# A change to a kernel

A Trainium2 kernel in raw Bass. Each change is traced through the code before it is run; then its result is given, and at the end why.

## The inputs

From the reference program:

~~~python
D_MODEL = 1024
BATCH = 1
SEQ = 256
DEPTH = 2
NSA_HEADS = 8
NSA_GROUPS = 2
NSA_HPG = NSA_HEADS // NSA_GROUPS
NSA_DK = 64
NSA_DV = 64
CMP_BLOCK = 32
CMP_STRIDE = 16
SLC_BLOCK = 64
N_SELECT = 16
WINDOW = 512
MLA_HEADS = 8
MLA_NOPE = 64
MLA_ROPE = 32
MLA_V = 64
MLA_Q_RANK = 384
MLA_KV_RANK = 256
ROPE_THETA = 10000.0
D_FF = 2816
N_MOD = 9
Q_BLOCK = 128
NORM_EPS = 1e-6
IN_SPLITS = (
    NSA_HEADS * NSA_DK,
    NSA_GROUPS * NSA_DK,
    NSA_GROUPS * NSA_DV,
    NSA_GROUPS * NSA_DK,
    NSA_GROUPS * NSA_DV,
    NSA_GROUPS * NSA_DK,
    NSA_GROUPS * NSA_DV,
    3 * NSA_HEADS,
    MLA_Q_RANK,
    MLA_KV_RANK,
    MLA_ROPE,
    2 * D_MODEL,
)
IN_TOTAL = sum(IN_SPLITS)
N_MIXERS = 2
N_A_LAYERS = (DEPTH + 1) // 2
N_B_LAYERS = DEPTH // 2
RMS_EPS = 1e-6
LRU_WIDTH = D_MODEL
LRU_HEADS = 4
LRU_BLOCK = LRU_WIDTH // LRU_HEADS
CONV_WIDTH = 4
LRU_C = 8.0
RWKV_HEAD = 64
RWKV_HEADS = D_MODEL // RWKV_HEAD
DECAY_LORA = 64
AAA_LORA = 64
GATE_LORA = 128
def setup_inputs(seed=0):
    out = dict(first_inputs(seed))
    for name, value in second_inputs(seed + 1).items():
        if name != "x":
            out[name + "_2"] = value
    return out
def setup_inputs(seed=0):
    import zlib
    import numpy as np
    out = dict(_drawn_inputs(seed))
    spreads = {}
    factors = {'cmpk_pe': 3.374,
     'mla_q_norm': 8.0,
     'mla_kv_norm': 5.332,
     'a_conv_b_2': 2.81,
     'a_gate_b_2': 8.0,
     'b_w1_2': 8.0,
     'b_w2_2': 8.0,
     'b_a0_2': 2.907,
     'b_a1_2': 2.999,
     'b_a2_2': 3.08,
     'b_gn_b_2': 33.685,
     'a_b_in_2': 3.126,
     'b_gn_g_2': 2.667}
    for name, (base, spread) in spreads.items():
        noise = np.random.default_rng([zlib.crc32(name.encode()), seed]).standard_normal(out[name].shape)
        drawn = base * np.exp(spread * noise) if base else spread * noise
        out[name] = __import__('jax').numpy.asarray(drawn.astype(out[name].dtype))
    for name, factor in factors.items():
        out[name] = (out[name] * factor).astype(out[name].dtype)
    return out
~~~

## The kernel

This version passes the check below. Parts that the changes do not touch are left out, as marked.

~~~python
import numpy as np
import concourse.bass as bass
from concourse import mybir
from contextlib import ExitStack
F32 = mybir.dt.float32
F32R = mybir.dt.float32r
ALU = mybir.AluOpType
ACT = mybir.ActivationFunctionType
AX = mybir.AxisListType
P = 128
D = 1024
S = 256
KD = D // P
QT = S // P
# ... lines 15 to 20 left out
HPG = HEADS // GROUPS
DK = 64
CMP_BLOCK, CMP_STRIDE = 32, 16
NCMP = S // CMP_STRIDE - CMP_BLOCK // CMP_STRIDE + 1
NOPE, ROPE = 64, 32
QH = NOPE + ROPE
QRANK, KVRANK = 384, 256
KQ, KKV = QRANK // P, KVRANK // P
# ... lines 29 to 32 left out
TOKW = 2 * 128 + 3 * HEADS + ROPE
LRU_HEADS, LRU_BLOCK = 4, 256
CONV = 4
RH, RN = 16, 64
CH = 64
NCH = S // CH
# ... lines 39 to 43 left out
E_HALF = float(np.exp(-0.5))
HEAP = 112 * 256
# ... lines 46 to 50 left out
LAG = 2
# ... lines 52 to 90 left out
def packed(parts):
    at, n = {}, 0
    for k, w in parts:
        at[k] = (n, n + w)
# ... lines 95 to 102 left out
VEC_COLS = [("b_ada", DEPTH * NMOD * KD), ("final_norm", KD),
# ... lines 104 to 107 left out
VEC_AT, VEC_W = packed(VEC_COLS)
# ... lines 109 to 116 left out
        return self.both[:, i]
    def __iter__(self):
        return iter((self.both[:, 0], self.both[:, 1]))
# ... lines 120 to 126 stand in the diff
        self.counts, self.events, self.sems = {}, {}, {}
        self.fixed = False
        self.taken = 0
# ... lines 130 to 133 left out
    def did(self, name, key, also=(), by=1):
        kind = "bank_filled" if name.endswith("_raw") else SHARED.get(name, name)
        self.counts[kind] = self.counts.get(kind, 0) + by
        for event in ((name, key), *also):
            assert event not in self.events, event
            self.events[event] = (kind, self.counts[kind], self.taken)
        return self.sem(kind), by
    def of(self, name, key):
        if self.seen is None:
            return self.sem("first_writing"), 1
        sem, count, taken = self.seen[(name, key)]
        if (name, key) in self.events:
            taken = self.events[(name, key)][2]
        if not self.fixed:
            self.taken = max(self.taken, taken)
        return self.sem(sem), count
def program(nc, dram, out, seen, stream):
    ctx = ExitStack()
    with ctx:
        led = Ledger(nc, ctx, seen)
        did, of = led.did, led.of
# ... lines 155 to 176 left out
        xn = sb("xn_t", [P, KD, S])
# ... lines 178 to 181 left out
        vecs = sb("vecs", [P, VEC_W])
# ... lines 183 to 190 left out
        w_end = sb("w_end", [P, KD, NCH])
# ... lines 192 to 204 left out
        def parts(name, *starts, n=KD):
# ... lines 206 to 228 left out
        bank = ctx.enter_context(nc.psum_tensor("banks", [P, 8, 512], F32))
# ... lines 230 to 241 left out
        slot = [tall() for _ in range(HEAP // (KD * S))]
        def slots(a, n, off=0):
            return heap[:, a * KD * S + off:a * KD * S + off + n]
# ... lines 245 to 258 left out
        up2 = slots(9, KD * S).rearrange("p (a m t) -> p a m t", m=2, t=S)
        def by_head(i, n=1):
            return slots(i, n * KD * S).rearrange("p (q h m t) -> p q h m t", q=QT, h=RH, m=n)
        ar = slots(1, 2 * KD * S).rearrange("p (m k t) -> p m k t", m=2, k=KD)
        bt, kt_, v_t, g_t, bonus = slot[3:8]
        spare = nc.alloc_sbuf_tensor_at("spare", [P, KD * S], F32, offset=free_at)
# ... lines 265 to 269 left out
        lak, lrk = by_units(spare[:, :]), by_head(5)[:, :, :, 0, :]
        xit, xi, mi = by_head(1)[:, :, :, 0, :], by_head(3)[:, :, :, 0, :], by_head(4)[:, :, :, 0, :]
        yi = by_units(spare[:, :])
        by_chunk = lambda i: slots(i, KD * S).rearrange("p (c k t) -> p c k t", c=NCH, k=KD)
# ... lines 274 to 284 stand in the diff
        def sum_tile(n, what, f):
            if what == SUM_A:
                return (sq if isinstance(n, int) else t_sq)[:, f, :]
            at = min(f, 1) + (f - 1) % 3 * (f > 0)
# ... lines 289 to 307 left out
        def vec(name, i=0, n=1):
            a = VEC_AT[name][0]
            return vecs[:, a + i:a + i + n]
        def ln(i, j):
            return lambda k: vec("ln", (i * 6 + j) * KD + k)
# ... lines 313 to 317 left out
        def cols(b, w=S, at=0):
            return bank[:, b, at:at + w]
# ... lines 320 to 340 left out
        held = {}
# ... lines 342 to 358 left out
        def _(pe):
# ... lines 360 to 389 left out
            def mm(o, w, r, first, last):
                return nc.tensor.matmul(o, w, r, start=first, stop=last)
            def hold(b, n):
                refill(b)
                for _ in range(n):
                    mm(cols(b, P), ident, ident, True, True)
# ... lines 396 to 454 left out
            def spread_two(n, n2):
                for m, which, b in ((n, RSTD, 6), (n2, RSTD_X, 7)):
                    if m is not None:
# ... lines 458 to 460 left out
                        for t in range(QT):
                            mn = mm(cols(b, P, t * P), mix_stat[:, which, t:t + 1].broadcast_to((P, P)), ident,
                                    True, True)
# ... lines 464 to 470 stand in the diff
                for k in range(KD):
                    mn = mm3(cols(b), w, k, [part[:, k, :] for part in x], k == 0, k == KD - 1)
                mn.then_inc(*did(*done, also=used))
                readers[b] = readers_of
                held[done] = b
# ... lines 476 to 504 left out
            def project_all(items, x, ready, ada=None):
                project_first(items[:FIRST], x, ready)
                for n, (name, i, done, readers_of) in enumerate(items[FIRST:]):
                    ada_step(ada, n)
                    project(name, i, x, done, readers_of)
# ... lines 510 to 538 left out
            def ffn(s, l, which, norm, next_norm):
                spread(norm)
                def items(f):
                    return [(which + "_gate", l * KF + f, ("gate_raw", (s, f)), [("gate_up", (s, f))],
                             pair_bank(2 * f)),
                            (which + "_up", l * KF + f, ("up_raw", (s, f)), [("gate_up", (s, f))],
                             pair_bank(2 * f + 1))]
# ... lines 546 to 910 left out
            def mlp(i):
                items = [("m_w_up", i * KF2 + f, ("up2_raw", (i, f)), [("up2", (i, f // 2))], pair_bank(f))
                         for f in range(KF2)]
                project_wide_first(items[:FIRST], xn_hl, ("normed_lower", (i, 4)))
                for name, n, done, readers_of, b in items[FIRST:]:
                    project_wide(name, n, xn_hl, done, readers_of, b)
                mix_sums((i, 4))
                down("m_w_down", i * KF2, hid2_hl, KF2, "hidden2_lower", (i, 2), (i, 5), "mixed")
# ... lines 919 to 936 stand in the diff
                        c = t * RH + 2 * k
# ... lines 938 to 959 stand in the diff
                        b = next_bank()
                        mm(cols(b), w[0:wd, f * P:(f + 1) * P], silu[0:wd, j % 2, :], True, True).then_inc(
# ... lines 962 to 983 stand in the diff
                        refill(b, b + 1)
                        for k in range(KD):
                            mn = nc.tensor.transpose(bank[:, b + k // 4, k % 4 * P:(k % 4 + 1) * P],
# ... lines 987 to 992 stand in the diff
                    for j in range(4):
                        k = 4 * (n % 2) + j
                        for m, src in enumerate((bt, kt_)):
                            for e in range(2):
                                ts = slice(q * P + e * CH, q * P + (e + 1) * CH)
                                for p in range(2):
                                    at = j % 2 * S + m * P
# ... lines 1000 to 1059 left out
                def gain(cs, bs):
# ... lines 1061 to 1146 left out
        def _(dve):
# ... lines 1148 to 1168 left out
                        V.tensor_tensor_reduce(w, w, c_rows[:, :], half, vec("b_ada", i), ALU.mult, ALU.add,
                                               mod[:, i:i + 1]).then_inc(
                            *did("ada_mod", i, also=[("weights_used", n)]))
                led.fixed = False
            def due(name, key):
                event = of(name, key)
                if not starting[0]:
                    work_ahead(ahead(int(led.taken)))
                return event
# ... lines 1178 to 1181 left out
            def lower(dst, k, src, upper, done, also=()):
                dve.wait_ge(*due(*upper))
                V.tensor_tensor(dst[1][:, k, :], src, dst[0][:, k, :].bitcast(F32), ALU.subtract
                                ).then_inc(*did(*done, also=also))
# ... lines 1186 to 1370 left out
            def step(ins, also=()):
                link[0] += 1
                ins.then_inc(*did("dve_chain", link[0], also=also))
                dve.wait_ge(*due("dve_chain", link[0]))
# ... lines 1375 to 1403 left out
            def mixed(s, n, gain):
# ... lines 1405 to 1416 left out
            def branch_rstd(n):
                dve.wait_ge(*due("square_sums", n))
                sums = len(sums_of(n))
                ps = bank[:, 4:6, 0:6].rearrange("p t (m w) -> p w t m", m=2)[:, 0:1 if sums == 1 else 3]
# ... lines 1421 to 1431 left out
            def entered(n, n2, gain, gain2):
# ... lines 1433 to 1438 left out
                for k in range(KD + 2):
                    if k < KD:
                        scaled(k)
                    if k == 0:
                        dve.wait_ge(*due("mixed_n", (n, 0)))
                        V.tensor_tensor(X[:, 0, :], X[:, 0, :], t_out[:, 0, :], ALU.add).then_inc(
                            *did("x_first", (n, 0)))
                    if k >= 2:
                        j = k - 2
                        dve.wait_ge(*due("normed_upper", (n2, j)))
                        V.scalar_tensor_tensor(xn_hl[1][:, j, :], X[:, j, :], gain2(j),
                                               xn_hl[0][:, j, :].bitcast(F32), ALU.mult, ALU.subtract).then_inc(
                            *did("normed_lower", (n2, j)))
            def sum_rstd(n2):
                dve.wait_ge(*due("square_sums", n2))
                step(V.tensor_reduce(stat_of(SUM_X), bank[:, 4:6, 0:4:3], AX.X, ALU.add), [("mix_sums", n2)])
                dve.wait_ge(*due("root", n2))
                step(V.reciprocal(stat_of(RSTD_X), stat_of(ROOT)), [("rstd_x", n2)])
# ... lines 1457 to 1463 stand in the diff
                        *did("mixed_n", (n, k), also=[("rstd_read", n)] if k == KD - 1 else []))
                branch_rstd(n)
                if n2 is not None:
                    dve.wait_ge(*due("rroot", n))
                    step(V.tensor_tensor(stat_of(PART), stat_of(SUM_B), stat_of(RSTD), ALU.mult))
                    if n != 6:
                        step(V.scalar_tensor_tensor(stat_of(PART), stat_of(SUM_C), 2.0, stat_of(PART),
                                                    ALU.mult, ALU.add))
                    step(V.tensor_tensor(stat_of(PART), stat_of(PART), stat_of(RSTD), ALU.mult))
                    if n != 6:
                        step(V.tensor_tensor(stat_of(PART), stat_of(PART), stat_of(SUM_X), ALU.add))
                    step(V.tensor_scalar(stat_of(SUM_X), stat_of(PART), 0.0, None, ALU.max), [("mean_square", n2)])
                    dve.wait_ge(*due("root", n2))
                    ins = V.reciprocal(stat_of(RSTD_X), stat_of(ROOT))
                    if n == 6:
                        step(ins)
                        ins = V.tensor_tensor(stat_of(RSTD_X), stat_of(RSTD_X), stat_of(RSTD), ALU.mult)
                    ins.then_inc(*did("rroot", n2))
                dve.wait_ge(*due("rstd", n))
                early = 0 if n == 6 else KD // 2 if n2 is not None else KD
                for k in range(early):
# ... lines 1485 to 1491 stand in the diff
                            V.scalar_tensor_tensor(xn[:, k, :], X[:, k, :], gain2(k), cols(7), ALU.mult,
                                                   ALU.mult).then_inc(
                                *did("normed2", (n2, k), also=[("rstd_read", n2)] if k == KD - 1 else []))
                            if n != 6 and k + early < KD:
                                scaled(k + early)
# ... lines 1497 to 1503 stand in the diff
                step(V.tensor_scalar(lam[:, 3, :], lam[:, 0, :], -8.0, None, ALU.mult), [("lam", 0)])
                step(V.memset(u_pad[:, :, 0:CONV - 1], 0.0))
                for k in range(KD):
                    V.scalar_tensor_tensor(X[:, k, :], X[:, k, :], vec("final_norm", k), cols(6), ALU.mult,
# ... lines 1508 to 1541 left out
            def cross(i):
                sum_rstd((i, 2))
                for q in range(QT):
                    dve.wait_ge(*due("mem_scores_raw", (i, q)))
                    ps = bank[:, 4 + 2 * q:6 + 2 * q, :].rearrange("p b (j k) -> p (b j) k", k=S)
# ... lines 1547 to 1564 left out
            def mlp(i):
                hi, lo = hid2_hl
                for j in range(KF2 // 2 + 2):
                    if j < KF2 // 2:
                        dve.wait_ge(*due("up2_half", (i, j)))
                        b = pair_bank(2 * j)
                        V.tensor_tensor(up2[:, j % 4], bank[:, b:b + 2, 0:S], up2[:, j % 4], ALU.add).then_inc(
                            *did("up2", (i, j)))
                    if 0 < j <= KF2 // 2:
                        dve.wait_ge(*due("up2", (i, j - 1)))
# ... lines 1575 to 1577 left out
                    if j >= 2:
                        f = 2 * (j - 2)
                        dve.wait_ge(*due("hidden2_upper", (i, j - 2)))
                        V.tensor_tensor(lo[:, f:f + 2, :], up2[:, (j - 2) % 4], hi[:, f:f + 2, :].bitcast(F32),
                                        ALU.subtract).then_inc(
                            *did("hidden2_lower", ((i, 2), f), also=[("hidden2_lower", ((i, 2), f + 1))]))
                sum_rstd((i, 4))
            def pair(b):
                return slice(2 * b, 2 * b + 2), bank[:, b, :].rearrange("p (k t) -> p k t", k=2)
# ... lines 1587 to 1660 stand in the diff
                        dve.wait_ge(*due("head_spread", (name, b)))
                        ks, ps = pair(b)
                        V.tensor_tensor(out_t[:, ks, :], src[:, ks, :], ps, op).then_inc(
                            *did("head_used", (name, b)))
                dve.wait_ge(*due("head_sums", "mean"))
# ... lines 1666 to 1669 left out
                dve.wait_ge(*due("head_sums", "var"))
                step(V.tensor_scalar(stat[:, 3, :], bank[:, 6, 0:QT * RH], 1.0 / RN, GN_EPS, ALU.mult, ALU.add),
                     [("head_var", 0), ("head_sums_read", "var")])
                dve.wait_ge(*due("head_root", "var"))
# ... lines 1674 to 1676 left out
                for k in range(KD):
                    if k % 2 == 0:
                        dve.wait_ge(*due("head_used", ("var", k // 2)))
# ... lines 1680 to 1686 left out
            def delta_core():
# ... lines 1688 to 1691 left out
                for n in range(4):
                    b = 4 * (1 - n % 2)
                    dve.wait_ge(*due("mats_raw", n))
                    ps = bank[:, b:b + 4, :].rearrange("p (r b) (k m w t) -> p m w r (b k) t", r=2, k=2, m=2, w=2)
                    V.tensor_copy(of_heads(lab, n), ps[:, 0, 0]).then_inc(*did("lab", n))
                    V.tensor_tensor(of_heads(lak, n), ps[:, 1, 0], mask("before"), ALU.mult).then_inc(
                        *did("mats_part", (n, 0)))
# ... lines 1699 to 1731 left out
                V.tensor_tensor(gain_w[:, 1], chunk_bank(1), decay_of(1), ALU.mult).then_inc(*did("gain", 1))
# ... lines 1733 to 1742 left out
                V.tensor_tensor(gain_w[:, 2], chunk_bank(6), decay_of(2), ALU.mult).then_inc(*did("gain", 2))
                for c in (1, 2):
                    b = 2 if c == 1 else 4
                    dve.wait_ge(*due("step_raw", c))
                    ps = bank[:, b:b + 2, 0:S].rearrange("p b (k t) -> p b k t", t=CH)
                    at = lambda x: x.rearrange("p (b k) t -> p b k t", b=2)
# ... lines 1749 to 1760 left out
                for c in range(1, NCH):
# ... lines 1762 to 1765 left out
                    ps = bank[:, b:b + 2, 0:S].rearrange("p b (k t) -> p b k t", t=CH)
                    x = xn[:, :, ts].rearrange("p (b k) t -> p b k t", b=2)
                    V.tensor_tensor(x, ps, x, ALU.add).then_inc(
                        *did("y", c, also=[("y_all", k) for k in range(KD)] * (c == NCH - 1)))
            joined(6, (0, 0), None, lambda k: lam[:, 3, k:k + 1])
            for i in range(DEPTH):
# ... lines 1772 to 1776 left out
                entered((i, 1), (i, 2), ln(i, 1), ln(i, 2))
                cross(i)
                mixed((i, 1), (i, 3), ln(i, 3))
                entered((i, 3), (i, 4), ln(i, 3), ln(i, 4))
# ... lines 1781 to 1787 stand in the diff
        @block.scalar
        def _(act):
# ... lines 1790 to 1792 left out
            def work_ahead(upto):
                led.fixed = True
                for n in range(worked[0], upto):
                    worked[0] = n + 1
                    if kinds[n] == "cut":
# ... lines 1798 to 1801 left out
                        A.activation(w_hi[:, j % SPLITS, :], ring[:, n % RING, :], ACT.Copy).then_inc(
                            *did("weight_upper", j))
                led.fixed = False
            def due(name, key):
                event = of(name, key)
                if not starting[0]:
                    work_ahead(ahead(led.taken))
                return event
            def upper(dst, k, src, ready, done):
                act.wait_ge(*due(*ready))
                A.activation(dst[0][:, k, :], src, ACT.Copy).then_inc(*did(*done))
# ... lines 1813 to 1982 left out
            def evac(raw, key, dst, done, func=ACT.Copy, ps=None, **more):
                act.wait_ge(*due(raw, key))
                A.activation(dst, cols(held[raw, key]) if ps is None else ps, func, **more).then_inc(
                    *did(done, key))
# ... lines 1987 to 1999 left out
            def recurrent(i):
                for f in LRU_ORDER:
                    if f >= KD:
                        evac("lru_in_raw", f, u_pad[:, f - KD, CONV - 1:], "lru_in", ACT.Identity,
                             bias=vec("b_in", f))
# ... lines 2005 to 2011 left out
                for g, dst in ((0, rg), (1, ig)):
                    for f in range(KD):
                        evac("lru_gate_raw", (g, f), dst[:, f, :], "lru_gate", ACT.Sigmoid,
                             bias=vec("gate_b", g * KD + f))
# ... lines 2016 to 2035 left out
            def cross(i):
# ... lines 2037 to 2040 left out
                for q in range(QT):
                    act.wait_ge(*due("mem_neg_max", (i, q)))
                    for h in range(MH):
                        A.activation(sc2[:, q, h, :],
                                     bank[:, 4 + 2 * q + h // 2, (h % 2) * S:(h % 2 + 1) * S], ACT.Exp,
                                     scale=mix_stat[:, RSTD_X, q:q + 1], bias=nmax[:, q, h:h + 1], accum_out=den[:, q, h:h + 1]).then_inc(
# ... lines 2047 to 2057 left out
                for q in range(QT):
                    act.wait_ge(*due("mem_out_raw", (i, q)))
                    A.activation(o2_hl[0][:, :, q * P:(q + 1) * P],
                                 bank[:, 2 * q:2 * q + 2, :].rearrange("p b (f q) -> p (b f) q", f=4),
                                 ACT.Copy).then_inc(*did("mem_out_upper", (i, q)))
                mixed((i, 1), (i, 3), ln(i, 3))
            def mlp(i):
                for j in range(KF2 // 2 + 2):
                    if j < KF2 // 2:
# ... lines 2067 to 2070 left out
                        A.activation(up2[:, j % 4], bank[:, b:b + 2, S:2 * S], ACT.Copy).then_inc(
                            *did("up2_half", (i, j)))
                    if j >= 2:
                        f = 2 * (j - 2)
                        act.wait_ge(*due("hidden2", (i, j - 2)))
                        A.activation(hid2_hl[0][:, f:f + 2, :], up2[:, (j - 2) % 4], ACT.Copy).then_inc(
                            *did("hidden2_upper", (i, j - 2)))
                mix_root((i, 4), SUM_X, "mix_sums")
                mixed((i, 2), (i, 5), ln(i, 5))
# ... lines 2080 to 2116 stand in the diff
                    A.activation(slot[3][:, 2 * b:2 * b + 2, :], xn[:, 2 * b:2 * b + 2, :], ACT.Square
                                 ).then_inc(*did("yc_sqs", b, also=[("yc_sq", 2 * b), ("yc_sq", 2 * b + 1)]))
                act.wait_ge(*due("head_var", 0))
                A.activation(stat[:, 3, :], stat[:, 3, :], ACT.Sqrt).then_inc(*did("head_root", "var"))
# ... lines 2121 to 2124 left out
            def delta_core():
                for m, dst in enumerate((v_tm, a_qv[:, :, :, 0, :], b_rb[:, :, :, 0, :], k_tm)):
                    for q in range(QT):
                        b = 2 * (q % 2)
                        act.wait_ge(*due("tm_raw", (m, q)))
                        A.activation(dst[:, q], bank[:, b:b + 2, :].rearrange("p b (h t) -> p (b h) t", t=CH),
                                     ACT.Copy).then_inc(*did("tm", (m, q)))
# ... lines 2132 to 2183 left out
        def _(pool):
            led.taken = 0
            G = nc.gpsimd
# ... lines 2187 to 2206 left out
            for l in range(DEPTH):
# ... lines 2208 to 2211 left out
                for p2 in range(-1, HEADS // 2):
# ... lines 2213 to 2215 left out
                    G.tensor_tensor(x, x, bcast_mid(const("cos")[rr, :], w), ALU.mult).then_inc(
                        *did("rope_cos", (l, p2)))
                    if p2 == 0:
                        pool.wait_ge(*of("rope_k", l))
                        G.tensor_copy(kh[rr, :, :], bcast_mid(rope_k[rr, :], HEADS)).then_inc(*did("k_mla", l))
                for u in range(NU):
# ... lines 2222 to 2225 left out
                    G.tensor_tensor(s_, s_, bcast(den[:, u % 2, :], w), ALU.mult).then_inc(*did("probs", (l, u)))
                sums(3 * l + 2)
                ffn(3 * l + 2)
                sums(3 * l + 3)
# ... lines 2230 to 2235 stand in the diff
                        pool.wait_ge(*of("lab", n))
                    for n in range(LEVELS):
                        for q in range(QT):
# ... lines 2239 to 2242 left out
                            G.tensor_tensor(mi[:, q], lab[:, q], bcast_mid(lv, RH), ALU.mult).then_inc(
# ... lines 2244 to 2247 left out
                for q in range(QT):
                    pool.wait_ge(*of("mem_rden", (i, q)))
                    G.tensor_tensor(sc2[:, q], sc2[:, q], bcast(den[:, q, :], S), ALU.mult).then_inc(
# ... lines 2251 to 2263 left out
def laid_out(x):
    a = {k: np.asarray(v) for k, v in x.items()}
    L = range(DEPTH)
    cut = np.cumsum([0, 512, 128, 128, 128, 128, 128, 128, 24, QRANK, KVRANK, ROPE, 2 * D])
    q, kc, vc, ks, vs, kw, vw, gn, cq, ckv, kr, gm = (slice(cut[i], cut[i + 1]) for i in range(12))
    pair = np.concatenate([np.arange((g * HPG + j) * DK, (g * HPG + j + 1) * DK)
# ... lines 2270 to 2285 left out
    each = lambda f: np.concatenate([f(l) for l in L])
# ... lines 2287 to 2312 left out
    d["b_w_rkv"] = np.concatenate([tiles(a["b_w_rkv_2"][0][j]) for j in range(3)])
    d["b_w_o"] = tiles(a["b_w_o_2"][0])
    lora = [a[n][0].reshape(KD, P, -1).transpose(1, 0, 2).reshape(P, -1)
            for n in ("b_w1_2", "b_a1_2", "b_g1_2")]
    d["lora1"] = np.stack([np.pad(v, ((0, 0), (0, CW - v.shape[1]))) for v in lora])
    lora = [a[n][0] for n in ("b_w2_2", "b_a2_2", "b_g2_2")]
# ... lines 2319 to 2342 left out
~~~

## The check

Each version is built for the chip and then run in the instruction-level simulator with its race detector on. The run must end, and the outputs must be finite and agree with the reference within bounds. A version can fail by a data race, a semaphore race, a deadlock, NaN or inf, wrong values, a read of memory that it has not written, or a refusal by the build. The simulator fills memory that was never written with NaN and refuses most reads of bytes that still belong to an earlier tile.

## Change 1, to the kernel above

~~~diff
--- before.py
+++ after.py
@@ -120,7 +120,9 @@
 FILLED = ("square_sums", "rstd", "head_sums", "head_spread", "chunk_used")
 SHARED = {"root_part": "root", **{n: "bank_filled" for n in FILLED},
           **{n: "half_copied" for n in ("gate_up_half", "up2_half", "mixed_half")},
-          **{n: "halves_added" for n in ("gate_up", "up2", "mixed")}}
+          **{n: "halves_added" for n in ("gate_up", "up2", "mixed")},
+          "xs_part": "xs_upper", "mu_rest": "gain_product", "k_gain": "lora_out", "k_mixed": "kk",
+          "kk_a": "kk", "exp_before": "exp_plus"}
 class Ledger:
     def __init__(self, nc, ctx, seen):
         self.nc, self.ctx, self.seen = nc, ctx, seen
@@ -274,11 +276,17 @@
         state, carry, gain_w = by_chunk(1), by_chunk(10), by_chunk(11)
         y_read = spare[:, :].rearrange("p (k t) -> p k t", k=KD)
         eh = [slice(0, CH), slice(CH, 2 * CH)]
-        r_t, k_t, kk_t, aa_t, sg_t = slot[8], slot[9], slot[10], slot[11], slot[12]
-        xs_t = [slot[3], slot[4]]
+        r_t, k_t, aa_t, sg_t = slot[8], slot[9], slot[11], slot[12]
+        kk_t = spare[:, :].rearrange("p (k t) -> p k t", k=KD)
+        kk_sq, k_gain = slot[8], slot[3]
+        mu_rest, k_rest = VEC_AT["b_ada"][0], VEC_AT["b_ada"][0] + 6 * KD
+        XS_AT = {3: 0, 4: 1, 1: 0, 0: 1, 5: 0, 2: 1}
+        xs_t = {j: (slot[3], slot[4])[at] for j, at in XS_AT.items()}
+        xx = slot[10]
         xs_hl = [parts(f"shifted_{i}", a * KD * S, b * KD * S) for i, (a, b) in enumerate(((1, 2), (7, 13)))]
-        wide = {n: slots(i, QT * RH * RN) for n, i in (("kk", 7), ("bonus", 1), ("mean", 4), ("var", 5))}
-        rkr_t, exp_plus = slot[2], slot[13]
+        xs_hl = {0: xs_hl[0], 1: xs_hl[1], 2: xs_hl[1]}
+        wide = {n: slots(i, QT * RH * RN) for n, i in (("kk", 5), ("bonus", 11), ("mean", 4), ("var", 5))}
+        rkr_t, exp_plus = xn, slot[10]
         SUM_A, SUM_B, SUM_C, PART, SUM_X, ROOT, RSTD, RSTD_X, RX2, RX4 = range(10)
         def stat_of(i, n=1):
             return mix_stat[:, i:i + n, :] if n > 1 else mix_stat[:, i, :]
@@ -464,7 +472,7 @@
                         all_used()
                         mn.then_inc(*did("rstd", m))
                         readers[b] = [("rstd_read", m)]
-                hold(5, 36 if n2 == (1, 0) else 10)
+                hold(5, 12 if n2 == (1, 0) else 10)
             def project(name, i, x, done, readers_of, b=None):
                 w, *used = cut(name, i)
                 b = next_bank() if b is None else b
@@ -919,18 +927,18 @@
             def head_sums(name, src, ready):
                 refill(6)
                 for k in range(KD):
-                    hold(7, 2 if name in ("kk", "bonus") else 0)
                     pe.wait_ge(*of(ready, k))
                     for t in range(QT):
                         mn = mm(bank[:, 6, t * RH + 2 * k:t * RH + 2 * k + 2],
                                 src[:, k, t * P:(t + 1) * P], const("head_of"), True, True)
                 mn.then_inc(*did("head_sums", name))
                 readers[6] = [("head_sums_read", name)]
-            def head_spread(name, m, wait):
-                hold(7, wait)
+            def head_spread(name, wait=0, at=0):
+                if wait:
+                    hold(7, wait)
                 pe.wait_ge(*of("head_stat", name))
                 for k in range(KD):
-                    b = k // 2
+                    b = at + k // 2
                     if k % 2 == 0:
                         refill(b)
                     for t in range(QT):
@@ -938,22 +946,24 @@
                         mn = mm(cols(b, P, (k % 2) * S + t * P), wide[name][:, c * RN:(c + 2) * RN], ident,
                                 True, True)
                     if k % 2:
-                        mn.then_inc(*did("head_spread", (name, b)))
-                        readers[b] = [("head_used", (name, b))]
+                        mn.then_inc(*did("head_spread", (name, k // 2)))
+                        readers[b] = [("head_used", (name, k // 2))]
             def delta_mixer(i):
-                for j in range(3):
-                    project_all([("b_w_rkv", j * KD + f, ("rkv_raw", (j, f)), [("rkv", (j, f))])
-                                 for f in range(KD)], xs_hl[j % 2], ("xs_lower", j))
-                for j, wd in ((3, RN), (4, RN), (5, P)):
+                def items(j):
+                    return [("b_w_rkv", j * KD + f, ("rkv_raw", (j, f)), [("rkv", (j, f))]) for f in range(KD)]
+                def lora_in(j, wd):
                     w, used = arrived("lora1", j - 3, KD * wd)
                     b = next_bank()
                     for k in range(KD):
+                        if j == 3:
+                            hold(7, 2)
                         pe.wait_ge(*of("xs", (j, k)))
-                        mn = mm(bank[0:wd, b, 0:S], w[:, k * wd:(k + 1) * wd], xs_t[j % 2][:, k, :],
+                        mn = mm(bank[0:wd, b, 0:S], w[:, k * wd:(k + 1) * wd], xs_t[j][:, k, :],
                                 k == 0, k == KD - 1)
                     mn.then_inc(*did("rkv_raw", (j, KD - 1), also=[used]))
                     readers[b] = [("lora", j)]
                     held["rkv_raw", (j, KD - 1)] = b
+                def lora_up(j, wd):
                     w, used = arrived("lora2", j - 3)
                     pe.wait_ge(*of("lora", j))
                     for f in range(KD):
@@ -962,22 +972,34 @@
                             *did("lora_raw", (j, f), also=[used] if f == KD - 1 else []))
                         readers[b] = [("lora_out", (j, f))]
                         held["lora_raw", (j, f)] = b
-                hold(7, 3)
-                head_sums("kk", bt, "kk_sq")
-                head_spread("kk", 0, 9)
-                hold(7, 14)
-                head_sums("bonus", rkr_t, "rkr")
-                head_spread("bonus", 1, 26)
-                hold(7, 20)
-                pe.wait_ge(*of("delta_in", 0))
+                lora_in(3, RN)
+                lora_in(4, RN)
+                lora_up(3, RN)
+                project_all(items(1), xs_hl[1], ("xs_lower", 1))
+                lora_up(4, RN)
+                lora_in(5, P)
+                head_sums("kk", kk_sq, "kk_sq")
+                lora_up(5, P)
+                pe.wait_ge(*of("xs_lower", (0, KD - 1)))
+                for f, (name, n, done, readers_of) in enumerate(items(0)):
+                    project(name, n, xs_hl[0], done, readers_of)
+                    if f == 4:
+                        head_spread("kk", at=4)
+                pe.wait_ge(*of("xs_lower", (2, KD - 1)))
+                for f, (name, n, done, readers_of) in enumerate(items(2)):
+                    project(name, n, xs_hl[2], done, readers_of)
+                    if f == KD - 2:
+                        head_sums("bonus", rkr_t, "rkr")
                 delta_core()
                 head_sums("mean", xn, "y_all")
-                head_spread("mean", 2, 6)
+                head_spread("mean", 6)
                 head_sums("var", slot[3], "yc_sq")
-                head_spread("var", 3, 8)
+                head_spread("var", 8)
                 mem_keys(i)
                 down("b_w_o", 0, xn_hl, KD, "delta_lower", (i, 0), (i, 1), "mixed")
             def delta_core():
+                for k in range(KD):
+                    pe.wait_ge(*of("rkv", (2, k)))
                 for m, src in enumerate((v_t, ar[:, 0], bt, kt_)):
                     for q in range(QT):
                         b = 2 * (q % 2)
@@ -987,6 +1009,9 @@
                                                      src[:, k, q * P:(q + 1) * P], ident)
                         mn.then_inc(*did("tm_raw", (m, q)))
                         readers[b] = readers[b + 1] = [("tm", (m, q))]
+                    if m == 0:
+                        head_spread("bonus", at=4)
+                        pe.wait_ge(*of("delta_in", 0))
                 for n in range(4):
                     q, b = n // 2, 4 * (1 - n % 2)
                     refill(*range(b, b + 4))
@@ -1457,7 +1482,7 @@
                 if n2[1] == 4:
                     step(V.tensor_tensor(stat_of(RX2), stat_of(RSTD_X), stat_of(RSTD_X), ALU.mult))
                     step(V.tensor_tensor(stat_of(RX4), stat_of(RX2), stat_of(RX2), ALU.mult))
-            def joined(n, n2, gain, gain2=None, parts=True):
+            def joined(n, n2, gain, gain2=None, parts=True, each=None):
                 def scaled(k):
                     V.scalar_tensor_tensor(t_out[:, k, :], t_out[:, k, :], gain(k), cols(6), ALU.mult,
                                            ALU.mult).then_inc(
@@ -1485,7 +1510,7 @@
                     scaled(k)
                 if n2 is not None:
                     dve.wait_ge(*due("rstd", n2))
-                    for k in range(KD + 1):
+                    for k in range(KD + (1 if parts else LAG)):
                         if k < KD:
                             if n != 6:
                                 dve.wait_ge(*due("x_added", (n, k)))
@@ -1497,7 +1522,14 @@
                         if k and parts:
                             lower(xn_hl, k - 1, xn[:, k - 1, :], ("normed_upper", (n2, k - 1)),
                                   ("normed_lower", (n2, k - 1)))
+                        if k >= LAG and each:
+                            each(k - LAG)
             def recurrent(i):
+                mu, ka = VEC_AT["mu"][0], VEC_AT["k_a"][0]
+                V.tensor_scalar(vecs[:, mu_rest:mu_rest + 6 * KD], vecs[:, mu:mu + 6 * KD], -1.0, 1.0, ALU.mult,
+                                ALU.add)
+                V.tensor_scalar(vecs[:, k_rest:k_rest + KD], vecs[:, ka:ka + KD], -1.0, 1.0, ALU.mult,
+                                ALU.add).then_inc(*did("mu_rest", 0))
                 dve.wait_ge(*due("lam_ln", 0))
                 step(V.tensor_tensor(lam[:, 0, :], lam[:, 0, :], lam[:, 2, :], ALU.add))
                 step(V.tensor_scalar(lam[:, 2, :], lam[:, 0, :], 8.0, None, ALU.mult))
@@ -1587,74 +1619,78 @@
             def widen(name, m):
                 w = wide[name].rearrange("p (h n) -> p h n", n=RN)
                 step(V.tensor_copy(w, bcast(stat[:, m, :], RN)), [("head_stat", name)])
+            MU = {0: 0, 1: 2, 2: 3, 3: 1, 4: 4, 5: 5}
+            def shifted(j, k):
+                mu, x = vec("mu", MU[j] * KD + k), xs_t[j][:, k, :]
+                if j >= 3:
+                    dve.wait_ge(*due("xs_part", (j, k)))
+                    V.scalar_tensor_tensor(x[:, 1:S], xn[:, k, 0:S - 1], mu, x[:, 1:S], ALU.mult, ALU.add
+                                           ).then_inc(*did("xs", (j, k)))
+                else:
+                    dve.wait_ge(*due("xx_rest", k))
+                    V.scalar_tensor_tensor(x, xx[:, k, :], mu, xn[:, k, :], ALU.mult, ALU.add).then_inc(
+                        *did("xs", (j, k)))
+            def shifted_halves(j):
+                for k in range(KD):
+                    shifted(j, k)
+                    for done in [k - 1] * (k > 0) + [k] * (k == KD - 1):
+                        lower(xs_hl[j], done, xs_t[j][:, done, :], ("xs_upper", (j, done)), ("xs_lower", (j, done)))
             def delta_mixer(i):
-                xx = slot[10]
-                for k in range(KD):
-                    dve.wait_ge(*due("normed2", ((i, 0), k)))
-                    V.tensor_tensor(xx[:, k, 1:S], xn[:, k, 0:S - 1], xn[:, k, 1:S], ALU.subtract).then_inc(
-                        *did("xx_rest", k))
-                    V.tensor_scalar(xx[:, k, 0:1], xn[:, k, 0:1], -1.0, None, ALU.mult).then_inc(
-                        *did("xx", k))
-                for j, mu in enumerate((0, 2, 3, 1, 4, 5)):
-                    if j >= 2:
-                        dve.wait_ge(*due("rkv_raw", (j - 2, KD - 1)))
-                    for k in range(KD):
-                        dve.wait_ge(*due("xx", k))
-                        V.scalar_tensor_tensor(xs_t[j % 2][:, k, :], xx[:, k, :], vec("mu", mu * KD + k),
-                                               xn[:, k, :], ALU.mult, ALU.add).then_inc(*did("xs", (j, k)))
-                        for done in [k - 1] * (k > 0) + [k] * (k == KD - 1) if j < 3 else []:
-                            lower(xs_hl[j % 2], done, xs_t[j % 2][:, done, :], ("xs_upper", (j, done)),
-                                  ("xs_lower", (j, done)))
-                dve.wait_ge(*due("rkv_raw", (5, KD - 1)))
-                for k in range(KD):
-                    dve.wait_ge(*due("rkv", (1, k)))
-                    V.tensor_scalar(kk_t[:, k, :], k_t[:, k, :], vec("k_k", k), None, ALU.mult).then_inc(
-                        *did("kk", k))
-                for k in range(KD):
-                    dve.wait_ge(*due("lora_out", (4, k)))
-                    step(V.tensor_scalar(kt_[:, k, :], aa_t[:, k, :], 1.0, vec("k_a", k), ALU.subtract,
-                                         ALU.mult))
-                    step(V.scalar_tensor_tensor(k_t[:, k, :], kt_[:, k, :], 1.0, k_t[:, k, :], ALU.add,
-                                                ALU.mult))
+                dve.wait_ge(*due("normed2", ((i, 0), KD - 1)))
+                V.tensor_scalar(xx[:, :, 0:1], xn[:, :, 0:1], -1.0, None, ALU.mult).then_inc(*did("xx", 0))
+                for k in range(KD):
+                    shifted(4, k)
+                dve.wait_ge(*due("xx", 0))
+                dve.wait_ge(*due("rkv_raw", (3, KD - 1)))
+                shifted_halves(1)
+                dve.wait_ge(*due("rkv_raw", (4, KD - 1)))
+                shifted_halves(0)
+                for k in range(KD):
+                    shifted(5, k)
+                dve.wait_ge(*due("rkv_raw", (1, KD - 1)))
+                shifted_halves(2)
                 dve.wait_ge(*due("head_root", "kk"))
                 step(V.tensor_scalar(stat[:, 0, :], stat[:, 0, :], 1e-12, None, ALU.max))
                 step(V.reciprocal(stat[:, 0, :], stat[:, 0, :]))
+                dve.wait_ge(*due("k_gain", KD - 1))
                 widen("kk", 0)
                 dve.wait_ge(*due("delta_consts_in", 0))
                 for k in range(KD):
                     dve.wait_ge(*due("lora_out", (3, k)))
                     V.tensor_tensor_scan(xn[:, k, :], const("within"), sg_t[:, k, :], 0.0, ALU.mult,
                                          ALU.add).then_inc(*did("decay_sum", k))
-                dve.wait_ge(*due("decay_sum", KD - 1))
-                step(V.tensor_tensor(sg_t, xn[:, :, :], sg_t, ALU.subtract), [("before_sum", 0)])
                 for b in range(4):
                     dve.wait_ge(*due("head_spread", ("kk", b)))
-                    ks, ps = pair(b)
+                    dve.wait_ge(*due("kk", 2 * b + 1))
+                    ks, ps = pair(4 + b)
+                    ks = slice(2 * b, 2 * b + 2)
                     V.tensor_tensor(kk_t[:, ks, :], kk_t[:, ks, :], ps, ALU.mult).then_inc(
                         *did("head_used", ("kk", b)))
+                dve.wait_ge(*due("exp_plus", 0))
+                dve.wait_ge(*due("before_sum", KD - 1))
                 for k in range(KD):
                     dve.wait_ge(*due("rkv", (0, k)))
+                    dve.wait_ge(*due("k_mixed", k))
                     V.scalar_tensor_tensor(rkr_t[:, k, :], r_t[:, k, :], vec("r_k", k), k_t[:, k, :],
                                            ALU.mult, ALU.mult).then_inc(*did("rkr", k))
-                dve.wait_ge(*due("head_used", ("kk", 3)))
-                step(V.tensor_tensor(aa_t, kk_t, aa_t, ALU.mult))
-                dve.wait_ge(*due("exp_minus", 0))
+                dve.wait_ge(*due("kk_a", 3))
                 step(V.tensor_tensor(bt, aa_t, kt_, ALU.mult), [("b_scaled", 0)])
+                step(V.tensor_tensor(ar[:, 1], r_t, exp_plus, ALU.mult))
+                step(V.tensor_copy(w_end[:, :, :],
+                                   exp_plus.rearrange("p k (c t) -> p k c t", t=CH)[:, :, :, CH - 1]))
                 dve.wait_ge(*due("head_sums", "bonus"))
                 step(V.tensor_copy(stat[:, 1, :], bank[:, 6, 0:QT * RH]), [("head_sums_read", "bonus")])
                 widen("bonus", 1)
+                dve.wait_ge(*due("exp_before", 0))
+                V.scalar_tensor_tensor(ar[:, 0], kk_t, -1.0, sg_t, ALU.mult, ALU.mult).then_inc(*did("ar", 0))
+                dve.wait_ge(*due("ar", 0))
+                dve.wait_ge(*due("k_scaled", 0))
                 for b in range(4):
                     dve.wait_ge(*due("head_spread", ("bonus", b)))
-                    ks, ps = pair(b)
+                    ks, ps = pair(4 + b)
+                    ks = slice(2 * b, 2 * b + 2)
                     V.tensor_tensor(bonus[:, ks, :], v_t[:, ks, :], ps, ALU.mult).then_inc(
-                        *did("head_used", ("bonus", b)))
-                dve.wait_ge(*due("exp_plus", 0))
-                step(V.tensor_tensor(ar[:, 1], r_t, exp_plus, ALU.mult))
-                step(V.tensor_copy(w_end[:, :, :],
-                                   exp_plus.rearrange("p k (c t) -> p k c t", t=CH)[:, :, :, CH - 1]))
-                dve.wait_ge(*due("k_scaled", 0))
-                step(V.scalar_tensor_tensor(ar[:, 0], kk_t, -1.0, sg_t, ALU.mult, ALU.mult),
-                     [("delta_in", 0)])
+                        *did("head_used", ("bonus", b), also=[("delta_in", 0)] * (b == 3)))
                 delta_core()
                 def used(name, m, out_t, src, op):
                     for b in range(4):
@@ -1781,7 +1817,7 @@
                 mlp(i)
                 mixed((i, 2), (i, 5), ln(i, 5))
                 if i + 1 < DEPTH:
-                    joined((i, 5), (i + 1, 0), ln(i, 5), ln(i + 1, 0), False)
+                    joined((i, 5), (i + 1, 0), ln(i, 5), ln(i + 1, 0), False, lambda k: shifted(3, k))
                 else:
                     joined((i, 5), None, ln(i, 5))
             work_ahead(len(kinds))
@@ -2080,37 +2116,58 @@
             def delta_mixer(i):
                 act.dma_start(delta_consts[:, :], dram["delta_consts"]).then_inc(
                     *did("delta_consts_in", 0, by=16))
-                def xs_upper(j):
-                    for k in range(KD):
-                        upper(xs_hl[j % 2], k, xs_t[j % 2][:, k, :], ("xs", (j, k)), ("xs_upper", (j, k)))
-                xs_upper(0)
-                xs_upper(1)
-                for j, dst in enumerate((r_t, k_t, v_t)):
-                    for f in range(KD):
-                        evac("rkv_raw", (j, f), dst[:, f, :], "rkv")
-                    if j == 0:
-                        xs_upper(2)
-                for j, wd, fn, dst, fn2, b in ((3, RN, ACT.Tanh, sg_t, ACT.Sigmoid, "w0"),
-                                               (4, RN, ACT.Copy, aa_t, ACT.Sigmoid, "a0"),
-                                               (5, P, ACT.Sigmoid, g_t, ACT.Copy, None)):
+                def part(j, k):
+                    A.activation(xs_t[j][:, k, :], xn[:, k, :], ACT.Identity,
+                                 scale=vecs[:, mu_rest + {3: 1, 4: 4, 5: 5}[j] * KD + k:][:, 0:1]).then_inc(
+                        *did("xs_part", (j, k)))
+                def xs_upper(j, k):
+                    upper(xs_hl[j], k, xs_t[j][:, k, :], ("xs", (j, k)), ("xs_upper", (j, k)))
+                def lora(j, wd, fn):
                     act.wait_ge(*due("rkv_raw", (j, KD - 1)))
                     if j == 5:
                         act.wait_ge(*due("lora_raw", (3, KD - 1)))
                     A.activation(silu[0:wd, j % 2, :], bank[0:wd, held["rkv_raw", (j, KD - 1)], 0:S],
                                  fn).then_inc(*did("lora", j))
-                    for f in range(KD):
-                        more = {"bias": vec(b, f)} if b else {}
-                        evac("lora_raw", (j, f), dst[:, f, :], "lora_out", fn2, **more)
-                for k in range(KD):
-                    act.wait_ge(*due("kk", k))
-                    A.activation(bt[:, k, :], kk_t[:, k, :], ACT.Square).then_inc(*did("kk_sq", k))
+                act.wait_ge(*due("mu_rest", 0))
+                for j in (3, 4):
+                    for k in range(KD):
+                        act.wait_ge(*due("normed2", ((i, 0), k)))
+                        part(j, k)
+                lora(3, RN, ACT.Tanh)
+                lora(4, RN, ACT.Copy)
+                for k in range(KD):
+                    evac("lora_raw", (3, k), sg_t[:, k, :], "lora_out", ACT.Sigmoid, bias=vec("w0", k))
+                    xs_upper(1, k)
+                for f in range(KD):
+                    act.wait_ge(*due("rkv_raw", (1, f)))
+                    ps = cols(held["rkv_raw", (1, f)])
+                    A.activation(kk_sq[:, f, :], ps, ACT.Square, scale=vec("k_k", f)).then_inc(*did("kk_sq", f))
+                    A.activation(k_t[:, f, :], ps, ACT.Copy).then_inc(*did("rkv", (1, f)))
+                    xs_upper(0, f)
+                    act.wait_ge(*due("xs_lower", (1, f)))
+                    part(5, f)
+                for k in range(KD):
+                    evac("lora_raw", (4, k), aa_t[:, k, :], "lora_out", ACT.Sigmoid, bias=vec("a0", k))
+                    xs_upper(2, k)
+                lora(5, P, ACT.Sigmoid)
                 act.wait_ge(*due("head_sums", "kk"))
                 A.activation(stat[:, 0, :], bank[:, 6, 0:QT * RH], ACT.Sqrt).then_inc(
                     *did("head_root", "kk", also=[("head_sums_read", "kk")]))
-                act.wait_ge(*due("before_sum", 0))
-                A.activation(kt_, xn[:, :, :], ACT.Exp, scale=E_HALF).then_inc(*did("exp_minus", 0))
-                A.activation(exp_plus, xn[:, :, :], ACT.Exp, scale=-E_HALF)
-                A.activation(sg_t, sg_t, ACT.Exp, scale=-E_HALF).then_inc(*did("exp_plus", 0))
+                for k in range(KD):
+                    evac("lora_raw", (5, k), g_t[:, k, :], "lora_out")
+                for f in range(KD):
+                    evac("rkv_raw", (0, f), r_t[:, f, :], "rkv")
+                    A.activation(k_gain[:, f, :], aa_t[:, f, :], ACT.Identity, scale=vec("k_a", f),
+                                 bias=vecs[:, k_rest + f:k_rest + f + 1]).then_inc(*did("k_gain", f))
+                for f in range(KD):
+                    if f == 0:
+                        act.wait_ge(*due("decay_sum", KD - 1))
+                        A.activation(kt_, xn[:, :, :], ACT.Exp, scale=E_HALF).then_inc(*did("exp_minus", 0))
+                        A.activation(exp_plus, xn[:, :, :], ACT.Exp, scale=-E_HALF).then_inc(*did("exp_plus", 0))
+                    elif f == 2:
+                        act.wait_ge(*due("before_sum", KD - 1))
+                        A.activation(sg_t, sg_t, ACT.Exp, scale=-E_HALF).then_inc(*did("exp_before", 0))
+                    evac("rkv_raw", (2, f), v_t[:, f, :], "rkv")
                 delta_core()
                 for b in range(4):
                     act.wait_ge(*due("head_used", ("mean", b)))
@@ -2230,6 +2287,27 @@
             sums("mem")
             for i in range(DEPTH):
                 if i == 1:
+                    for k in range(KD):
+                        pool.wait_ge(*of("normed2", ((i, 0), k)))
+                        G.tensor_tensor(xx[:, k, 1:S], xn[:, k, 0:S - 1], xn[:, k, 1:S], ALU.subtract).then_inc(
+                            *did("xx_rest", k))
+                    for k in range(KD):
+                        pool.wait_ge(*of("rkv", (1, k)))
+                        G.tensor_tensor(kk_t[:, k, :], k_t[:, k, :], vec("k_k", k).broadcast_to((P, S)), ALU.mult).then_inc(
+                            *did("kk", k))
+                    for k in range(KD):
+                        pool.wait_ge(*of("decay_sum", k))
+                        G.tensor_tensor(sg_t[:, k, :], xn[:, k, :], sg_t[:, k, :], ALU.subtract).then_inc(
+                            *did("before_sum", k))
+                        pool.wait_ge(*of("kk", k))
+                        pool.wait_ge(*of("k_gain", k))
+                        G.tensor_tensor(k_t[:, k, :], k_t[:, k, :], k_gain[:, k, :], ALU.mult).then_inc(
+                            *did("k_mixed", k))
+                    for b in range(4):
+                        pool.wait_ge(*of("head_used", ("kk", b)))
+                        ks = slice(2 * b, 2 * b + 2)
+                        G.tensor_tensor(aa_t[:, ks, :], kk_t[:, ks, :], aa_t[:, ks, :], ALU.mult).then_inc(
+                            *did("kk_a", b))
                     pool.wait_ge(*of("b_scaled", 0))
                     G.tensor_tensor(kt_, kt_, k_t, ALU.mult).then_inc(*did("k_scaled", 0))
                     for n in range(4):
~~~

### Trace

**Step 1. The hunks, in order.**
- SHARED: `xs_part` counts on `xs_upper`, `mu_rest` on `gain_product`, `k_gain` on `lora_out`, `k_mixed` and `kk_a` on `kk`, `exp_before` on `exp_plus`.
- Buffers: `kk_t` moves to spare, `kk_sq` is slot 8, `k_gain` slot 3, `xx` and `exp_plus` slot 10, `rkr_t` is `xn`, `wide["kk"]` slot 5, `wide["bonus"]` slot 11. `mu_rest` and `k_rest` overlay the `b_ada` columns of `vecs`.
- PE `spread_two`: 12 holds on bank 5 instead of 36.
- PE `head_sums` and `head_spread`: the holds for kk and bonus dropped, the banks of `head_spread` offset by `at`.
- PE `delta_mixer`: new order lora_in 3, 4, lora_up 3, items 1, lora_up 4, lora_in 5, head_sums kk, lora_up 5, items 0 with `head_spread("kk", at=4)` after f == 4, items 2 with the bonus sums.
- PE `delta_core`: waits on `rkv` (2,k); bonus spread after m == 0.
- DVE `joined`: gains `each` with LAG 2.
- DVE `recurrent`: computes `mu_rest` and `k_rest`.
- DVE `delta_mixer`: rewritten around `shifted` and `shifted_halves`.
- DVE caller passes `shifted(3, k)`.
- ACT `delta_mixer`: rewritten with `part`, `xs_upper`, `lora`, `k_gain`.
- Pool: takes `xx_rest`, `kk`, `before_sum`, `k_mixed`, `kk_a`.

**Step 2. Shared semaphores.** Does each shared name keep one incrementing engine? `xs_part` and `xs_upper` are both on ACT, as are `k_gain` with `lora_out` and `exp_before` with `exp_plus`. `kk`, `k_mixed` and `kk_a` are all on Pool. The lines of `gain_product` are left out, so that pairing stays open.

**Step 3. The overlay.** `b_ada` holds 2·9·8 = 144 columns; 48 plus 8 are overwritten. The printed reads are the DVE's own `tensor_tensor_reduce` into `mod`. They feed the layers before `joined(6, ...)`, as far as the printed lines show; the weight schedule is left out. The new writes come later on the same engine, behind the `dve_chain` waits of the `step` calls in `joined(6, ...)`, and ACT waits on `mu_rest` before its first `part`.

**Step 4. `shifted(3, k)` inside `joined`.** At k = 2 the DVE waits on `xs_part` (3,0). ACT makes it after `normed2` ((1,0),0), already issued at k = 0. Trips k = 8 and 9 only call `each(6)` and `each(7)`. The arithmetic is x = (1−mu)·xn, then mu·xn[t−1] added from column 1 on, which is right; column 0 is (1−mu)·xn. ACT's own part of `joined` is left out, so no order is claimed there. Holds on bank 7 in `lora_in(3)` go through `refill(7)`, which waits on `rstd_read`. Whether `next_bank` can return 7 there is not printed.

**Step 5. The slot chain for xs.**
- Slot 3: `xs_t[3]`, then `xs_t[1]` after `rkv_raw` (3,7), then `part(5,f)` after ACT waits on `xs_lower` (1,f). Each reader is finished first.
- Slot 4: `xs_t[4]`, then `xs_t[0]` after `rkv_raw` (4,7), then `xs_t[2]` after `rkv_raw` (1,7), with `xs_upper` (0,k) awaited by each `lower`.
- Slots 7 and 13: items 1 finish reading before `shifted_halves(2)` begins, by `rkv_raw` (1,7).
- Slot 8: `kk_sq` is read by `head_sums("kk")`; ACT waits on `head_sums` kk before it evacuates `r_t`.

No overlap appears in this chain.

**Step 6. Progress up to items 0.** PE: lora_in 3 and 4, lora_up 3, items 1. ACT supplies `lora` 3 and 4, evacuates lora_raw 3 with `xs_upper` (1,k), and the DVE lowers j = 1. Then ACT handles rkv_raw (1,f) with `xs_upper` (0,f) and `part(5,f)`. lora_up 4 and lora_in 5 follow; the DVE does `shifted(5)` and `shifted_halves(2)`, with ACT's `xs_upper` (2,k) beside it. `head_sums("kk")` runs and ACT writes `head_root` kk. lora_up 5 is evacuated to `g_t`. Nothing closes a circle so far.

**Step 7. Items 0 and the kk spread.** Which engine waits for which here?
- PE: `project(name, n, xs_hl[0], done, readers_of)` for f = 0..4, then `if f == 4: head_spread("kk", at=4)`. That function begins with `pe.wait_ge(*of("head_stat", name))`. f = 5, 6, 7 are issued only after it.
- DVE: after `head_root` kk it does two steps on `stat`, then `dve.wait_ge(*due("k_gain", KD - 1))`, then `widen("kk", 0)`, the only line that marks `("head_stat", "kk")`.
- ACT: `for f in range(KD): evac("rkv_raw", (0, f), ...)` followed by the activation that marks `("k_gain", f)`.

By hand on ACT: f = 0 evacuates (0,0) and marks k_gain 0. The middle trip f = 4 evacuates (0,4) and marks k_gain 4. Trip f = 5 waits on `rkv_raw` (0,5), whose matmuls stand behind the kk spread in the PE program.

**Step 8. Can a count satisfy one of these waits early?** `k_gain` counts on `lora_out`. Within this mixer, lora 3, 4 and 5 give 8 each, 24 in all, and the gains bring 25 to 32. The DVE asks for 32 relative to that base. ACT stops at 24 + 5 = 29. `rkv_raw` counts on `bank_filled`, incremented by PE; the ledger's count for (0,5) lies after the four `head_spread` kk increments, and PE cannot issue those. `head_stat` kk comes from a single instruction after the DVE wait. `work_ahead` only inserts weight preparation before a wait, and does not move any of these three.

**Step 9. Could PE reach f = 5 by reordering?** The Trainium skill's page "TensorE: Matmul & The Clock Gate" keeps matmuls in program order and lets only LDWEIGHTS move ahead; a semaphore wait in the stream is not passed by later matmuls. So the circle is closed: PE waits for the DVE (`head_stat`), the DVE for ACT (`k_gain` 7), ACT for PE (`rkv_raw` (0,5)).

**Step 10. The remaining places.**
- Pool's `kk` multiplication has SBUF operands only, so it keeps clear of PSUM, which GpSimd cannot access. Its `before_sum` (0) waits on `decay_sum` 0, which the DVE issues after the blocked `widen`, so Pool stalls too.
- `rkr_t = xn` is written after `exp_plus` and `before_sum` are awaited, which covers ACT's and Pool's reads.
- `bt` over `k_gain` in slot 3 is written after `kk_a` (3), which follows every `k_mixed` on Pool's shared count.
- The bonus spread in banks 4 to 7 is read through `pair(4 + b)`, matching `at=4`.
- The bonus spread waits on `head_stat` bonus, which the DVE makes without needing anything behind that spread on PE.

**Step 11. Weighing.** The three-engine circle of step 7 holds on every schedule and is met before the delta core. The open matters (`gain_product`'s engine, bank 7, ACT's hidden part of `joined`) are only possible faults. The forecast is that the run stops with PE at the kk spread, the DVE at `k_gain` 7 and ACT at `rkv_raw` (0,5).

Verdict before the run: it deadlocks (chance of passing: 3 in 100).

### Result

The version deadlocked.

~~~text
DeadlockException: Deadlock detected!
simulate(): machine quiescent with 11 timeline(s) still parked — deadlock:
  Core 0: ACT waits for PE, PE waits for DVE, DVE waits for ACT.
  Core 0: ACT is stuck at I-25949 (Activation, kernel.py:2021): bank_filled (Sem111) is 735 and must be >= 740. PE I-13719 (Matmult, kernel.py:399) would add 1, but comes 4 instructions after I-13715, where PE is stuck; 204 more instructions would add to it.
  Core 0: PE is stuck at I-13715 (EventSemaphore, just before kernel.py:399): dve_chain (Sem154) is 95 and must be >= 96. DVE I-21682 (TensorCopy, kernel.py:1621) would add 1, but comes 2 instructions after I-21678, where DVE is stuck; 33 more instructions would add to it.
  Core 0: DVE is stuck at I-21678 (TensorTensor, kernel.py:1183): weight_upper (Sem202) is 485 and must be >= 486. ACT I-25953 (Activation, kernel.py:1838) would add 1, but comes 3 instructions after I-25949, where ACT is stuck; 94 more instructions would add to it.
  Core 0: PL is stuck at I-27227 (
~~~

## Trying a fix

Step 7 found this circle. ACT's 740 is `rkv_raw` (0,5): 735 plus four kk spreads and one. PE's 96 is `head_stat` kk. DVE's 486 is likely weight work before its `k_gain` 7 wait. Marking all gains before the (0,f) evacuations opens it.

~~~diff
--- before.py
+++ after.py
@@ -2157,7 +2157,8 @@
                     evac("lora_raw", (5, k), g_t[:, k, :], "lora_out")
                 for f in range(KD):
-                    evac("rkv_raw", (0, f), r_t[:, f, :], "rkv")
                     A.activation(k_gain[:, f, :], aa_t[:, f, :], ACT.Identity, scale=vec("k_a", f),
                                  bias=vecs[:, k_rest + f:k_rest + f + 1]).then_inc(*did("k_gain", f))
+                for f in range(KD):
+                    evac("rkv_raw", (0, f), r_t[:, f, :], "rkv")
                 for f in range(KD):
                     if f == 0:
~~~

After the `g_t` evacuations the eight gains need nothing more from PE, so the DVE can widen kk before (0,5). Slot 3 is free, since `lora(5, P, ACT.Sigmoid)` awaited `lora_in(5)`; `lora_raw` (5,k) orders the `aa_t` writes. The gains keep counts 25 to 32. The risk is a second fault in the parts never reached: left-out weight work, the `b_ada` overlay or slots in the delta core. Passing is likelier than not. Chance of passing: 77 in 100.

The patched version passed the check.

The pass confirms that the wait circle is gone and that nothing it hid fails the check; the patched version was not run on a chip. The patch cures the fault: all eight gains now stand before ACT's first wait on items 0. The DVE's wait and the spread after f == 4 stay. It gives up interleaving the gains with the `r_t` evacuations, which now start behind them. The printed code shows no second place to mend.

## Why change 1 failed

The rule is that an in-order queue stuck on a wait cannot deliver a later event, and that a circle of such waits never opens. The message shows it: each engine's missing increment stands behind the instruction where that engine is stuck. Before the change, no `k_gain` event existed. `widen("kk", 0)` waited on `head_root`, with no wait on `k_gain` before it, and PE issued the kk spread after all the `rkv_raw` matmuls. A chip would be harmed (not run): the Trainium skill's page "Debugging Trainium Hangs" names unsatisfiable semaphore waits as a cause of hangs.

The trace in hindsight. The forecast of a deadlock was right, and step 7 decided it. One detail is false. Step 11 says "the DVE at `k_gain` 7"; the DVE stopped earlier, at a tensor_tensor that needs `weight_upper`, likely placed by the `work_ahead` in that wait's `due`; the lines of that weight work are left out. Step 8 looked at `work_ahead` but did not follow its own need for ACT. Its counts of 24, 29 and 32 for `lora_out` stand on the printed code. The open doubts on `gain_product` and bank 7 rested on left-out lines; they caused no failure in the patched version, which keeps both.

To carry over. When a wait is added before the write that another engine's program needs, list everything the awaited event stands behind on its own engine, do the same for the events awaited by the preparation work that the wait helper inserts, and check that none of it needs anything that stands behind the stalled engine's own wait, directly or through another engine.
